# A change to a kernel

A Trainium2 kernel in Tile. Each change is traced through the code before it is run; then its result is given, and at the end why.

## The inputs

From the reference program:

~~~python
D_MODEL = 1024
BATCH = 1
SEQ = 512
DEPTH = 2
GRID_W = 64
CTX_LEN = 256
N_MIXERS = 3
N_HEADS = 16
N_KV_HEADS = 4
HEAD_DIM = 64
Q_PER_KV = N_HEADS // N_KV_HEADS
WINDOW = 128
ATTN_BLOCK = 128
ATTN_SCALE = HEAD_DIM ** -0.5
ROPE_BASE = 10000.0
ROPE_FREQS = HEAD_DIM // 4
CHUNK = 128
GMLP_WIDTH = D_MODEL
GMLP_GROUPS = 8
GMLP_GROUP_DIM = GMLP_WIDTH // GMLP_GROUPS
CONV_WIDTH = 3
N_EXPERTS = 16
N_EXPERT_GROUPS = 4
EXPERTS_PER_GROUP = N_EXPERTS // N_EXPERT_GROUPS
TOP_K = 2
D_EXPERT = 512
MOE_BLOCK = 128
ALPHA = (2 * DEPTH) ** 0.25
BETA = (8 * DEPTH) ** -0.25
LN_EPS = 1e-5
kernel_name = "hybrid_dit_interleaved_moe"
_drawn_inputs = setup_inputs
def setup_inputs(seed: int = 0) -> dict:
    key = jax.random.key(seed)
    keys = jax.random.split(key, 32)
    kgen = (keys[i] for i in range(32))
    D = D_MODEL
    def nrm(shape, scale):
        return jax.random.normal(next(kgen), shape, jnp.float32) * scale
    n_a = len(range(0, DEPTH, N_MIXERS))
    n_b = len(range(1, DEPTH, N_MIXERS))
    n_c = len(range(2, DEPTH, N_MIXERS))
    qkv_width = (N_HEADS + 2 * N_KV_HEADS) * HEAD_DIM
    return {
        "x": nrm((BATCH, SEQ, D), 1.0),
        "c": nrm((BATCH, D), 1.0),
        "ctx": nrm((BATCH, CTX_LEN, D), 1.0),
        "c_ctx": nrm((D,), 1.0),
        "w_mod": nrm((DEPTH, D, 6 * D), 0.5 * D ** -0.5),
        "b_mod": nrm((DEPTH, 6 * D), 0.02),
        "ln1_g": 1.0 + nrm((DEPTH, D), 0.02),
        "ln1_b": nrm((DEPTH, D), 0.02),
        "ln2_g": 1.0 + nrm((DEPTH, D), 0.02),
        "ln2_b": nrm((DEPTH, D), 0.02),
        "router_w": nrm((D, N_EXPERTS), D ** -0.5),
        "router_bias": nrm((N_EXPERTS,), 0.01),
        "moe_w1": nrm((DEPTH, N_EXPERTS, D, D_EXPERT), D ** -0.5),
        "moe_w3": nrm((DEPTH, N_EXPERTS, D, D_EXPERT), D ** -0.5),
        "moe_w2": nrm((DEPTH, N_EXPERTS, D_EXPERT, D), BETA * D_EXPERT ** -0.5),
        "a_w_qkv": nrm((n_a, D, qkv_width), D ** -0.5),
        "a_w_o": nrm((n_a, N_HEADS * HEAD_DIM, D), BETA * (N_HEADS * HEAD_DIM) ** -0.5),
        "a_sink": nrm((n_a, N_HEADS), 0.5),
        "b_w_in": nrm((n_b, D, 2 * GMLP_WIDTH), D ** -0.5),
        "b_b_in": nrm((n_b, 2 * GMLP_WIDTH), 0.02),
        "b_ln_g": 1.0 + nrm((n_b, GMLP_WIDTH), 0.02),
        "b_ln_b": nrm((n_b, GMLP_WIDTH), 0.02),
        "b_w_s": nrm((n_b, GMLP_GROUPS, CHUNK, CHUNK), 0.5 * CHUNK ** -0.5),
        "b_b_s": 1.0 + nrm((n_b, CHUNK, GMLP_GROUPS), 0.02),
        "b_w_out": nrm((n_b, GMLP_WIDTH, D), BETA * GMLP_WIDTH ** -0.5),
        "c_w_in": nrm((n_c, D, 3 * D), D ** -0.5),
        "c_w_conv": nrm((n_c, CONV_WIDTH, D), CONV_WIDTH ** -0.5),
        "c_w_out": nrm((n_c, D, D), BETA * D ** -0.5),
    }
def setup_inputs(seed=0):
    import zlib
    import numpy as np
    out = dict(_drawn_inputs(seed))
    spreads = {}
    factors = {'ctx': 5.907,
     'b_mod': 3.123,
     'a_sink': 64.0,
     'b_b_in': 8.0,
     'b_ln_g': 64.0,
     'b_ln_b': 64.0,
     'b_b_s': 38.935,
     'router_bias': 2.708}
    for name, (base, spread) in spreads.items():
        noise = np.random.default_rng([zlib.crc32(name.encode()), seed]).standard_normal(out[name].shape)
        drawn = base * np.exp(spread * noise) if base else spread * noise
        out[name] = jnp.asarray(drawn.astype(out[name].dtype))
    for name, factor in factors.items():
        out[name] = (out[name] * factor).astype(out[name].dtype)
    return out
~~~

## The kernel

This version passes the check below. Parts that the changes do not touch are left out, as marked.

~~~python
import math
from contextlib import ExitStack, contextmanager
import concourse.bass as bass
import concourse.tile as tile
from concourse import mybir
from concourse._compat import with_exitstack
F32 = mybir.dt.float32
F32R = mybir.dt.float32r
BF = mybir.dt.bfloat16
I32 = mybir.dt.int32
AF = mybir.ActivationFunctionType
OP = mybir.AluOpType
AX = mybir.AxisListType
ALPHA = 4.0 ** 0.25
EPS = 1e-5
D = 1024
T = 512
NT = 4
E = 16
NEG = -1.0e30
OOB = 16384.0
NS, NP, NU = 28, 12, 8
LOOK = 25
VIS = ([(-1, 64), (-1, 64), (4, 96), (0, 128), (8, 64), (5, 96), (6, 96), (9, 64), (7, 96), (1, 128), (10, 64), (11, 64),
# ... lines 25 to 27 left out
NOV = 10
NR = E - 2
def units_of(l):
    r, row = [], NOV * 128
    for v, (_, cap) in enumerate(VIS[l]):
        o = 0
        while o < cap:
            left = min(cap - o, 128 - row % 128)
            n = max(m for m in (128, 64, 32) if m <= left)
            r.append((v, o, n, row))
            o, row = o + n, row + n
    assert row % 128 == 0 and [u[2] for u in r[-2:]] == [64, 64]
    return r, row
UNITS = [units_of(l)[0] for l in range(2)]
ZR = [units_of(l)[1] - 128 for l in range(2)]
C_ID, C_COS, C_SIN, C_T16, C_PAIR, C_MISC, C_CAP, C_KEEP = 0, 128, 384, 640, 896, 912, 944, 1072
C_MP, C_MN, C_IOTA, C_TRI, C_SEL, C_SELX, C_END = 1072, 1200, 1328, 1456, 1584, 1712, 1840
def make_consts():
# ... lines 46 to 57 left out
    sgn = np.tile(np.concatenate([-np.ones(16), np.ones(16)]), 2)[None, :]
# ... lines 59 to 71 left out
    for l in range(2):
# ... lines 73 to 76 left out
        for v, (r, n) in enumerate(VIS[l]):
            k = NR + v if r < 0 else r
            cap[k], base[k] = n, first[v]
        a[:, C_CAP + 64 * l:C_CAP + 64 * l + E] = cap
# ... lines 81 to 83 left out
def hybrid_kernel(ctx: ExitStack, tc: tile.TileContext, A, out):
    nc = tc.nc
    V, SC, PE, GP, SP = nc.vector, nc.scalar, nc.tensor, nc.gpsimd, nc.sync
    cst = ctx.enter_context(tc.tile_pool(name="cst", bufs=1))
    S = ctx.enter_context(tc.tile_pool(name="s", bufs=NS))
    XP = ctx.enter_context(tc.tile_pool(name="xp", bufs=6))
    sm = ctx.enter_context(tc.tile_pool(name="sm", bufs=1))
    ps = ctx.enter_context(tc.tile_pool(name="ps", bufs=2, space=bass.MemoryType.PSUM))
    dr = ctx.enter_context(tc.tile_pool(name="dr", bufs=1, space=bass.MemoryType.DRAM))
    pass
    uid = [0]
    def nid():
        uid[0] += 1
        return uid[0]
    def slot(shape, dt=F32, nm="s"):
        return S.tile(shape, dt, name=f"{nm}{nid()}", tag="s")
    def xslot(shape, dt=F32, nm="x"):
        return XP.tile(shape, dt, name=f"{nm}{nid()}", tag="x")
    def pslot():
        return PP[0].tile([128, 640], F32, name=f"P{nid()}", tag="P")
    def hslot(shape, dt=F32, nm="h"):
        return PP[0].tile(shape, dt, name=f"{nm}{nid()}", tag="h")
    def uslot(shape, dt=F32, nm="u"):
        return PP[0].tile(shape, dt, name=f"{nm}{nid()}", tag="u")
    def psA():
        return ps.tile([128, 1024], F32, name=f"pa{nid()}", tag="A", bufs=2)
    def psB():
        return ps.tile([128, 512], F32, name=f"pb{nid()}", tag="B", bufs=2)
    def psT(dt=F32):
        return ps.tile([128, 512], dt, name=f"pt{nid()}", tag="T", bufs=2)
    def small(shape, dt=F32, nm="m", bufs=2):
        return sm.tile(shape, dt, name=f"{nm}_{nid()}", tag=nm, bufs=bufs)
    def tt2(shape, dt=F32, nm="t"):
        return sm.tile(shape, dt, name=f"{nm}_{nid()}", tag="t2", bufs=9)
    pieces = [("mod", 0, j) for j in range(16)]
    pieces += [("cT", 0), ("cT", 1)] + [("qkv", j) for j in range(4)]
    pieces += [("xT", j) for j in range(4)]
    pieces += [("qkv", j) for j in range(4, 12)]
    pieces += [("mt", 0, j) for j in range(16, 48)]
    for j in range(48):
        pieces += [("mt", 1, j)]
        if 20 <= j < 20 + 2 * NOV and j % 2:
            pieces += [("zero", (j - 20) // 2)]
    pieces += [("wo", j) for j in range(8)]
    def moe_pieces(l):
        r, us = [], UNITS[l]
        def use(v, js):
            r.extend(p for p in [("moe", l, v, j) for j in js] if p not in r)
        for i, (v, o, n, row) in enumerate(us):
            use(v, range(8))
            if i:
                use(us[i - 1][0], range(8, 12))
            if i == 1:
                use(v, range(8, 12))
        use(us[-1][0], range(8, 12))
        return r
    pieces += moe_pieces(0)
    pieces += [("winv", j) for j in range(8)] + [("winu", j) for j in range(8)]
    pieces += [("ws",)] + [("wout", j) for j in range(8)]
    pieces += moe_pieces(1)
    pos = {p: i for i, p in enumerate(pieces)}
    KSPLIT = ("qkv", "wo", "winv", "winu", "wout")
    raws, pairs, wdma = {}, {}, [None]
    issued, nsplit = [0], [0]
    LS, LR = [4], [8]
    limit = [pos["moe", 0, 2, 0]]
    regs = {}
    def issue(n):
        while issued[0] < min(n, limit[0]):
            p = pieces[issued[0]]
            if p[0] == "moe" and p[2] > 1:
                raws[p] = slot([128, 1024], F32, "ring")
                fetch(p[1], VIS[p[1]][p[2]][0], p[3], raws[p])
                issued[0] += 1
                continue
            if p[0] == "zero":
                with tc.issue_after(wdma[0].ins):
                    SP.dma_start(ydr[p[1] * 128:(p[1] + 1) * 128, :].rearrange("p (a b) -> p a b", b=128),
                                 zero[:, None, :].to_broadcast([128, D // 128, 128]))
                issued[0] += 1
                continue
            src = A[p[0]]
            for q in (p[1], NR + p[2], p[3]) if p[0] == "moe" else p[1:]:
                src = src[q]
            t = slot([128, 1024], F32, "raw")
            wdma[0] = SP.dma_start(t, src)
            raws[p] = t
            issued[0] += 1
    why = "an expert's number, and a count of blocks that the number of tokens bounds"
    def fetch(l, r, j, t):
        if (l, r) not in regs:
            regs[l, r] = nc.values_load(RT[l]["int"][0:1, r:r + 1], engines=[mybir.EngineType.SP], min_val=0,
                                        max_val=E - 1, skip_runtime_bounds_check_because=why)
        SP.dma_start(t, A["moe"][l, bass.ds(regs[l, r], 1), j].rearrange("a p n -> (a p) n"))
    def split(src):
        hi = slot([128, 1024], F32R, "wh")
        lo = slot([128, 1024], F32R, "wl")
        SC.copy(hi, src)
        V.tensor_sub(lo, src, hi.bitcast(F32))
        return hi, lo
    def ensure_split(n):
        while nsplit[0] < min(n, limit[0]):
            p = pieces[nsplit[0]]
            if p[0] not in KSPLIT:
                if p[0] == "zero":
                    issue(nsplit[0] + 1)
                elif nsplit[0] not in used:
                    return
            else:
                issue(nsplit[0] + 1)
                pairs[p] = split(raws[p])
            nsplit[0] += 1
    used = set()
    def raw(*p):
        i = pos[p]
        used.add(i)
        issue(i + 1)
        return raws[p]
    def hl(*p):
        ensure_split(pos[p] + 1)
        return pairs[p]
    def adv(*p):
        i = pos[p]
        issue(i + 1 + LR[0])
        ensure_split(i + 1 + LS[0])
        issue(i + 1 + LS[0] + LR[0])
    zero = cst.tile([128, 128], F32, name="zero")
    GP.memset(zero, 0.0)
    cols = cst.tile([128, 328], F32, name="cols")
    SP.dma_start(cols, A["cols"])
# ... lines 214 to 221 left out
    cc = cst.tile([128, C_KEEP], F32, name="cc")
    SP.dma_start(cc, A["consts"][:, :C_KEEP])
    issue(10)
    sinkv = cst.tile([128, 16], F32, name="sinkv")
    SP.dma_start(sinkv, A["sink"].to_broadcast([128, 16]))
    rb = cst.tile([128, 16], F32, name="rb")
    SP.dma_start(rb, A["rbias"].to_broadcast([128, 16]))
    onesf = cst.tile([128, 128], F32, name="onesf")
    GP.memset(onesf, 1.0)
    idf = cc[:, C_ID:C_ID + 128]
    cs = cst.tile([128, 8, 32], F32, name="cs")
    SC.activation(cs[:, :, 0:16], cvec[:, 0:8, None].to_broadcast([128, 8, 16]), AF.Silu)
    SC.activation(cs[:, :, 16:32], cvec[:, 8:16, None].to_broadcast([128, 8, 16]), AF.Silu)
    sel2 = cst.tile([128, 2], F32R, name="sel2")
    V.tensor_copy(sel2[:, 0:1], ct[:, C_SEL - C_KEEP:C_SEL - C_KEEP + 1])
    V.tensor_copy(sel2[:, 1:2], ct[:, C_SELX - C_KEEP:C_SELX - C_KEEP + 1])
    idr = cst.tile([128, 128], F32R, name="idr")
    V.tensor_copy(idr, idf)
    idb = cst.tile([128, 128], BF, name="idb")
    V.tensor_copy(idb, idf)
    mk = cst.tile([128, 2, 128], BF, name="mk")
    V.tensor_copy(mk.rearrange("p a b -> p (a b)"), ct[:, C_MP - C_KEEP:C_MP - C_KEEP + 256])
    iotab = cst.tile([128, 128], BF, name="iotab")
    V.tensor_copy(iotab, ct[:, C_IOTA - C_KEEP:C_IOTA - C_KEEP + 128])
    trib = cst.tile([128, 128], BF, name="trib")
    V.tensor_copy(trib, ct[:, C_TRI - C_KEEP:C_TRI - C_KEEP + 128])
    onesb = cst.tile([128, 128], BF, name="onesb")
    V.memset(onesb, 1.0)
    selr = cst.tile([128, 128], F32R, name="selr")
    V.tensor_copy(selr, ct[:, C_SEL - C_KEEP:C_SEL - C_KEEP + 128])
    nsink = cst.tile([128, 16], F32, name="nsink")
    V.tensor_scalar(nsink, sinkv, -1.0, None, op0=OP.mult)
    aux = cst.tile([128, 4, 4], BF, name="aux")
    GP.memset(aux, 0.0)
    V.tensor_copy(aux[:, :, 0], cc[:, C_MISC:C_MISC + 1].to_broadcast([128, 4]))
    V.tensor_copy(aux[:, :, 1], cc[:, C_MISC + 1:C_MISC + 5])
    GP.memset(aux[:, :, 2], 1.0)
    mdr = dr.tile([8, D], F32, name="mdr")
    hdr = dr.tile([T, D], F32, name="hdr")
    ydr = dr.tile([max(ZR) + 1, D], F32, name="ydr")
    for z in ZR:
        SP.dma_start(ydr[z:z + 1, :].rearrange("o (a b) -> (o a) b", b=128), zero[0:8, :])
    mcol = cst.tile([128, 16, 2], F32, name="mcol")
    mv = [cst.tile([128, 48], F32, name=f"mv{l}") for l in range(2)]
    gacc = {}
    def gemv(j):
        w = raw("mod", 0, j)
        if j % 4 == 0:
            gacc[0] = psB()
        p = gacc[0]
        c0 = (j // 2 % 2) * 256
        for k in range(4):
            PE.matmul(p[32 * k:32 * k + 32, c0:c0 + 256], cs[:, (j % 2) * 4 + k, :], w[:, k * 256:(k + 1) * 256],
                      start=(j % 2 == 0), stop=(j % 2 == 1), skip_group_check=True)
        adv("mod", 0, j)
        if j % 4 < 3:
            return
        n = j // 4
        ph = tt2([128, 512], F32R, "gph")
        pl = tt2([128, 512], F32R, "gpl")
        SC.copy(ph, p)
        V.tensor_sub(pl, p, ph.bitcast(F32))
        q = psT()
        for c in range(4):
            PE.matmul(q[:, 2 * c:2 * c + 2], ph[:, c * 128:(c + 1) * 128], sel2, start=(c == 0), stop=False,
                      skip_group_check=True)
            PE.matmul(q[:, 2 * c:2 * c + 2], pl[:, c * 128:(c + 1) * 128], sel2, start=False, stop=True,
                      skip_group_check=True)
        m = mcol[:, n * 4:n * 4 + 4, :]
        V.tensor_tensor(m, q[:, 0:8].rearrange("p (c t) -> p c t", t=2),
                        bcol[:, 0, n * 4:n * 4 + 4, None].to_broadcast([128, 4, 2]), op=OP.add)
        if n >= 2:
            V.tensor_scalar(m, m, 1.0, None, op0=OP.add)
    def gemt(l, j):
        w = raw("mt", l, j)
        if (j % 4 != 3 if l else j % 2):
            V.scalar_tensor_tensor(w, w, 1.0, srow[0], op0=OP.mult, op1=OP.mult, accum_out=mv[l][:, j:j + 1])
        else:
            GP.tensor_mul(w, w, srow[0])
            SC.activation(w, w, AF.Identity, accum_out=mv[l][:, j:j + 1])
        adv("mt", l, j)
        if j % 8 < 7:
            return
        i = j // 8
        m = mv[l][:, i * 8:i * 8 + 8]
        V.tensor_add(m, m, bcol[:, l, i * 8:i * 8 + 8])
        if i in (1, 4):
            V.tensor_scalar(m, m, 1.0, None, op0=OP.add)
        if i >= 2:
            q = psT()
            PE.transpose(q[0:8, 0:128], m, idf)
            r = tt2([8, 128], F32, "gr")
            SC.copy(r, q[0:8, 0:128])
            SC.dma_start(mdr[l * 4 + i - 2].rearrange("(a b) -> a b", b=128), r)
    def load_row(ap, nm="row", alloc=slot, q=SC):
        t = alloc([128, D], F32, nm)
        q.dma_start(t, ap.to_broadcast([128, D]))
        return t
    LS[0], LR[0] = 4, 14
    srow = []
    for j in range(16):
        gemv(j)
        if j == 11:
            srow.append(load_row(A["crow"], q=SP))
            SC.activation(srow[0], srow[0], AF.Silu)
    def hsplit(src, hi, lo, k, col, n):
        g, b = mcol[:, 8 + k, col:col + 1], mcol[:, k, col:col + 1]
        tmp = tt2([128, 512], F32, "ht")[:, :n]
        V.tensor_scalar(tmp, src, g, b, op0=OP.mult, op1=OP.add)
        SC.activation(hi, src, AF.Identity, bias=b, scale=g)
        V.tensor_sub(lo, tmp, hi.bitcast(F32))
    cT, hT = {}, {}
    att = ExitStack()
    PP = [att.enter_context(tc.tile_pool(name="ph", bufs=8))]
    for a in range(2):
        cr = raw("cT", a)
        hi, lo = slot([128, 4, 256], F32R, "cTh"), slot([128, 4, 256], F32R, "cTl")
        for k in range(4):
            hsplit(cr[:, k * 256:(k + 1) * 256], hi[:, k, :], lo[:, k, :], a * 4 + k, 1, 256)
            cT[a * 4 + k] = (hi[:, k, :], lo[:, k, :])
        adv("cT", a)
    for j in range(4):
        hl("qkv", j)
    for a in range(4):
        xr = raw("xT", a)
        hi, lo = hslot([128, 2, 512], F32R, "hTh"), hslot([128, 2, 512], F32R, "hTl")
        for k in range(2):
            hsplit(xr[:, k * 512:(k + 1) * 512], hi[:, k, :], lo[:, k, :], a * 2 + k, 0, 512)
            hT[a * 2 + k] = (hi[:, k, :], lo[:, k, :])
        issue(pos["xT", a] + 1 + LR[0])
    def proj(p, h, i, w, c):
        r = slice(i * 128, (i + 1) * 128)
        for j in range(4):
            wh, wl = hl(w, 4 * c + j)
            for kk in range(2):
                k = 2 * j + kk
                hh, hlo = h[k]
                o = slice(kk * 512, kk * 512 + 512)
                PE.matmul(p, hh[:, r], wh[:, o], start=(k == 0), stop=False)
                PE.matmul(p, hh[:, r], wl[:, o], start=False, stop=False)
                PE.matmul(p, hlo[:, r], wh[:, o], start=False, stop=(k == 7))
    def rope(p, t, nh):
# ... lines 364 to 383 left out
    def flush():
        while todo:
            todo.pop(0)()
    def kv_unit(i):
        p = psB()
        proj(p, hT if i < 4 else cT, i % 4, "qkv", 0)
        flush()
        if i < 4:
            kr = rope(p[:, :256], i, 4)
        else:
            kr = tt2([128, 512], F32, "rp1")[:, :256]
            V.tensor_copy(kr, p[:, 0:256])
        SC.copy(Vt[i // 3][:, i % 3, :], p[:, 256:512])
        kv_ = kr.rearrange("p (g d) -> p g d", d=64)[:, :, None, :].to_broadcast([128, 4, 2, 64])
        kh = tt2([128, 4, 2, 64], F32R, "kh")
        kl = tt2([128, 4, 2, 64], F32R, "kl")
        SC.copy(kh, kv_)
        V.tensor_tensor(kl, kv_, kh.bitcast(F32), op=OP.subtract)
        def tail():
            for s, src in ((0, kh), (1, kl)):
                pt = psT(F32R)
                for g in range(4):
                    PE.transpose(pt[:, g * 128:(g + 1) * 128], src[:, g].rearrange("p a d -> p (a d)"), idr)
                pv = pt.bitcast(F32).rearrange("p (g n) -> p g n", g=4)
                cp = SC.copy if s == 0 else V.tensor_copy
                if i < 4:
                    for b in range(2):
                        cp(kT[s][b][:, :, i * 128:(i + 1) * 128], pv[:, 2 * b:2 * b + 2])
                else:
                    cp(kTc[s][:, :, (i - 4) * 128:(i - 3) * 128], pv)
        todo.append(tail)
    LS[0], LR[0] = 4, 5
    for i in (4, 5, 0, 1, 2, 3):
        kv_unit(i)
    nmod = [16]
    def gem(n):
        for _ in range(n):
            if nmod[0] < 96:
                gemt(nmod[0] // 48, nmod[0] % 48)
                nmod[0] += 1
    def q_unit(c, t):
        p = psB()
        proj(p, hT, t, "qkv", 1 + c)
        flush()
        qr = rope(p, t, 8).rearrange("p (h d) -> p h d", d=64)
        qbs = []
        for s in range(2):
            qb = tt2([128, 4, 2, 64], F32R, "qb")
            SC.copy(qb[:, :, 0, :], qr[:, s * 4:s * 4 + 4])
            V.tensor_tensor(qb[:, :, 1, :], qr[:, s * 4:s * 4 + 4], qb[:, :, 0, :].bitcast(F32), op=OP.subtract)
            qbs.append(qb)
        qT[c, t] = slot([128, 8, 128], F32R, "qT")
        def tail():
            for s in range(2):
                pt = psT(F32R)
                for h in range(4):
                    PE.transpose(pt[:, h * 128:(h + 1) * 128], qbs[s][:, h].rearrange("p a d -> p (a d)"), idr)
                (SC.copy if s == 0 else V.tensor_copy)(qT[c, t][:, s * 4:s * 4 + 4, :],
                                                       pt.bitcast(F32).rearrange("p (g n) -> p g n", g=4))
        todo.append(tail)
    for c in range(2):
        adv("qkv", 4 * (c + 1) - 1)
        for t in range(4):
            q_unit(c, t)
            gem(4)
    flush()
    OT = {}
    LR[0] = 6
    def att_unit(t, p, prev):
        lo, hi = max(t - 1, 0), min(t + 2, 4)
        n = (hi - lo) * 128
        base = 512 - n
        tot = n + 256
        P = {}
        nm = small([128, 8], F32, "nm")
        sums = small([128, 8], F32, "sums")
        pv = att_pv(*prev) if prev else iter(())
        for j in range(8):
            g = p * 2 + j // 4
            q = qT[p, t][:, j, :]
            s2 = psA()
            PE.matmul(s2[:, base:512], q, kT[0][g // 2][:, g % 2, lo * 128:hi * 128], start=True, stop=False)
            PE.matmul(s2[:, base:512], q, kT[1][g // 2][:, g % 2, lo * 128:hi * 128], start=False, stop=False)
            PE.matmul(s2[:, 512:768], q, kTc[0][:, g, :], start=True, stop=False)
            PE.matmul(s2[:, 512:768], q, kTc[1][:, g, :], start=False, stop=True)
            if t > 0:
                PE.matmul(s2[:, base:base + 128], idb, mk[:, 0, :], start=False, stop=(t == 3))
            if t < 3:
                PE.matmul(s2[:, 384:512], idb, mk[:, 1, :], start=False, stop=True)
            reg = s2[:, base:768]
            P[j] = pslot()[:, :tot]
            V.tensor_scalar(P[j], reg, -0.125, nsink[:, p * 8 + j:p * 8 + j + 1], op0=OP.mult, op1=OP.min,
                            accum_out=nm[:, j:j + 1])
            SC.activation(P[j], P[j], AF.Exp, bias=nm[:, j:j + 1], scale=-1.0, accum_out=sums[:, j:j + 1])
            next(pv, None)
        es = small([128, 8], F32, "es")
        V.tensor_add(es, sinkv[:, p * 8:p * 8 + 8], nm)
        SC.activation(es, es, AF.Exp)
        V.tensor_add(es, sums, es)
        V.reciprocal(es, es)
        for _ in pv:
            pass
        return P, list(range(lo, hi)) + [4, 5], es
    def after(i, b, c=mybir.DependencyClass.NoSync):
        tc.add_manual_dep(i.ins, b.ins.name, mybir.DependencyInfo(
            c, mybir.DependencyReason.DATA), reason="order")
    def together(m, ready):
        after(m, ready, mybir.DependencyClass.Sync)
    def att_pv(t, p, P, kbs, es):
        po = psB()
        dg = [tt2([128, 4, 128], F32, "dg") for _ in range(2)]
        for a in range(2):
            gd = GP.tensor_tensor(dg[a], idf[:, None, :].to_broadcast([128, 4, 128]),
                                  es[:, a * 4:a * 4 + 4, None].to_broadcast([128, 4, 128]), op=OP.mult)
        nb = len(kbs)
        late = []
        for i, kb in enumerate(kbs):
# ... lines 501 to 508 left out
            def mm(i=i, kb=kb, tl=tl, cp=cp):
                m = []
                with tc.high_priority():
                    for a in range(2):
                        g = 2 * p + a
                        m.append(PE.matmul(po[a * 64:(a + 1) * 64, :], Vt[kb // 3][:, kb % 3, g * 64:(g + 1) * 64],
                                           tl[:, a, :], start=(i == 0), stop=(i == nb - 1), skip_group_check=True))
                together(m[0], cp)
# ... lines 517 to 533 left out
    PP[0] = att.enter_context(tc.tile_pool(name="pp", bufs=NP))
    prev = None
    for t in range(4):
        for p in range(2):
            cur = att_unit(t, p, prev)
            prev = (t, p) + cur
            gem(6)
    for _ in att_pv(*prev):
        pass
    gem(96)
    att.close()
    PP[0] = ctx.enter_context(tc.tile_pool(name="pu", bufs=NU))
    def ln_stats(z, w):
        st = small([128, 2, 6], F32, w + "st")
        for i in range(2):
            V.bn_stats(st[:, i, :], z[:, i * 512:(i + 1) * 512])
        return ln_rstd(st, w)
    def ln_rstd(st, w):
        mv = small([128, 2], F32, w + "mv")
        V.bn_aggr(mv, st)
        v = small([128, 3], F32, w + "nv")
        V.tensor_scalar(v[:, 0:1], mv[:, 1:2], EPS, None, op0=OP.add)
        y = newton([v[:, i:i + 1] for i in range(3)], w)
        nmr = small([128, 1], F32, w + "nm")
        V.scalar_tensor_tensor(nmr, mv[:, 0:1], -1.0, y, op0=OP.mult, op1=OP.mult)
        return y, nmr
    @contextmanager
    def in_order(*engines):
        traced = nc.cur_bb.bb.instructions
        n = len(traced)
        yield
        before = {}
        for i in traced[n:]:
            for e in engines:
                if i.engine == e.engine:
                    if e in before:
                        tc.add_manual_dep(i, before[e].name, mybir.DependencyInfo(
                            mybir.DependencyClass.NoSync, mybir.DependencyReason.DATA), reason="order")
                    before[e] = i
    def last_norm(l, X, py, gf):
        R = RT[l]
# ... lines 575 to 581 left out
        def rows(t, u, y):
            for n in range(2):
                PE.matmul(o[t][n], R["oT"][n * 64:n * 64 + 64, u, t * 128:(t + 1) * 128], y[n * 64:n * 64 + 64, :],
                          start=(u == 0), stop=(u == 1))
        for t in range(4):
            rows(t, 0, R["yp"])
        def add(t, n):
            ns = slice(n * 512, n * 512 + 512)
            V.scalar_tensor_tensor(X[t][:, ns], o[t][n], 1.0, X[t][:, ns], op0=OP.mult, op1=OP.add,
                                   accum_out=s[:, t, n:n + 1])
        def mean(t):
            V.tensor_scalar(nmu[:, t:t + 1], s[:, t, 0:1], s[:, t, 1:2], -1.0 / D, op0=OP.add, op1=OP.mult)
            for n in range(2):
                j = tt2([128, 512], F32, "sq")
                SC.activation(j, X[t][:, n * 512:n * 512 + 512], AF.Square, bias=nmu[:, t:t + 1],
                              accum_out=q[:, t, n:n + 1])
        def var(t):
            w = v[t // 2][:, 0, t % 2:t % 2 + 1]
            V.tensor_scalar(w, q[:, t, 0:1], q[:, t, 1:2], 1.0 / D, op0=OP.add, op1=OP.mult)
            V.tensor_scalar(w, w, EPS, None, op0=OP.add)
        def norm(i):
            var(2 * i)
            var(2 * i + 1)
            y = newton([v[i][:, k] for k in range(3)], "x", 2)
            nmr = small([128, 2], F32, "xm")
            V.tensor_mul(nmr, nmu[:, 2 * i:2 * i + 2], y)
            return y, nmr
# ... lines 609 to 618 left out
    def newton(v, w, n=1):
# ... lines 620 to 626 left out
        for i in range(3):
            if n == 1:
                V.scalar_tensor_tensor(u, y, v[i], y, op0=OP.mult, op1=OP.mult)
            else:
                V.tensor_mul(u, y, y)
                V.tensor_mul(u, u, v[i])
# ... lines 633 to 635 left out
    RT = {}
    NG = [ZR[l] // 128 + 1 - NOV for l in range(2)]
    def ln1_rows(l):
        ga = load_row(mdr[l * 4:l * 4 + 1, :], alloc=uslot)
        g1 = load_row(A["ln1_g"][l:l + 1, :], alloc=uslot)
        b1 = load_row(A["ln1_b"][l:l + 1, :], alloc=uslot)
        SC.mul(g1, g1, ALPHA)
        SC.mul(b1, b1, ALPHA)
# ... lines 644 to 656 left out
        R = {}
# ... lines 658 to 661 left out
        V.tensor_copy(R["be"], q[:, 0:16])
# ... lines 663 to 682 left out
        def logits():
            pt = psT()
            for k in range(4):
                PE.transpose(pt[:, k * 128:(k + 1) * 128], x[:, n * 512 + k * 128:n * 512 + (k + 1) * 128], idf)
            zt = tt2([128, 512], F32, "zt")
            SC.copy(zt, pt)
            for k in range(4):
                PE.matmul(lg[:, t * 16:(t + 1) * 16], zt[:, k * 128:(k + 1) * 128], RT[l]["rwg"][:, n * 4 + k, :],
                          start=(t + n + k == 0), stop=(n + k == 4), skip_group_check=True)
        return logits
    def route(l, s):
        R = RT[l]
# ... lines 695 to 698 left out
        def order(v, n, r, a, b):
            vj = v[:, :, None, :].to_broadcast([128, n, 4, 4])
            vi = v[:, :, :, None].to_broadcast([128, n, 4, 4])
            V.tensor_tensor(a, vj, vi, op=OP.is_equal)
            V.tensor_tensor(a, a, pair[:, None, :, :].to_broadcast([128, n, 4, 4]), op=OP.mult)
            V.tensor_tensor(b, vj, vi, op=OP.is_gt)
            V.tensor_add(a, a, b)
            V.tensor_reduce(r, a, axis=AX.X, op=OP.add)
# ... lines 707 to 727 left out
    def plan(l):
        R = RT[l]
# ... lines 730 to 765 left out
        def places():
            kr = R["kr"] = small([128, 4, 16], F32, "pkr", 1)
            V.tensor_copy(kr[:, :, NR:], R["key"][:, :, NR:])
            for i in range(2):
                ts = slice(2 * i, 2 * i + 2)
                q = tt2([128, 2, NR, NR], F32, "pq")
                V.tensor_tensor(q, R["key"][:, ts, None, :NR].to_broadcast([128, 2, NR, NR]),
                                pm[:, None].to_broadcast([128, 2, NR, NR]), op=OP.mult)
                V.tensor_reduce(kr[:, ts, :NR], q, axis=AX.X, op=OP.add)
        def rows():
            def al(x):
                return x[:, None, :].to_broadcast([128, 4, 16])
# ... lines 778 to 789 left out
            Q = small([128, 4, 16], F32, "pQ", 1)
# ... lines 791 to 824 left out
    def tokens(gi, hot, n):
        p = psB()
        for i in range(n):
            for t in range(4):
                oh = small([128, 128], BF, "oh", 6)
                hot(oh, i, t)
                PE.matmul(p[:, i * 4:i * 4 + 4], oh, aux[:, t, :], start=(i == 0 and t == 0), stop=(t == 3),
                          skip_group_check=True)
        r = small([128, NOV, 4], F32, "sr")[:, :n]
        V.tensor_copy(r.rearrange("p a b -> p (a b)"), p[:, :n * 4])
        ix = small([128, NOV], F32, "six")[:, :n]
        iv = small([128, NOV], F32, "siv")[:, :n]
        V.scalar_tensor_tensor(ix, r[:, :, 1], 128.0, r[:, :, 0], op0=OP.mult, op1=OP.add)
        V.tensor_scalar(iv, r[:, :, 2], -OOB, OOB, op0=OP.mult, op1=OP.add)
        return V.tensor_add(gi, ix, iv)
    def slots(l, g0, g1):
        R = RT[l]
        def hot(oh, i, t):
            r0 = (NOV + g0 + i) * 128
            for v, (r, cap) in enumerate(VIS[l]):
                a = next(row for w, o, n, row in UNITS[l] if w == v)
                c0, c1 = max(a, r0), min(a + cap, r0 + 128)
                if c0 < c1:
                    k = R["key"][:, t, NR + v:NR + v + 1] if r < 0 else R["kr"][:, t, r:r + 1]
                    V.tensor_scalar(oh[:, c0 - r0:c1 - r0], iotab[:, :c1 - c0], k, -float(c0 - a), op0=OP.subtract,
                                    op1=OP.is_equal)
        return tokens(R["gi"][:, g0:g1], hot, g1 - g0)
    last = [None]
    def gather(gi, xg=None):
        if xg is None:
            xg = uslot([128, D], F32, "xg")
        GP.memset(xg, 0.0)
        last[0] = GP.indirect_dma_start(out=xg, out_offset=None, in_=hdr,
                                        in_offset=bass.IndirectOffsetOnAxis(ap=gi, axis=0),
                                        bounds_check=T - 1, oob_is_err=False)
        return xg
    def to_xT(l, xg, xt=None):
        xt = xt or uslot([128, 8, 128], F32, "xt")
        for a in range(2):
            pt = psT()
# ... lines 865 to 867 left out
            for k in range(4):
# ... lines 869 to 871 left out
                if a:
                    SC.activation(o, i, AF.Identity, bias=b, scale=g)
                else:
                    V.tensor_scalar(o, i, g, b, op0=OP.mult, op1=OP.add)
        return xt
    def parts(n, p):
        if n == 128:
            return [p[:, h * 512:h * 512 + 512] for h in range(2)]
        return [p[h * n:h * n + n, :n * 8] for h in range(128 // n)]
    def gemm1(n, xt, c, get, adv):
        p = psA() if n == 128 else psB()
        to = parts(n, p)
        for k in range(8):
            w = get(k).rearrange("p (m h c) -> p h m c", m=2, h=len(to))
            for h, o in enumerate(to):
                PE.matmul(o.rearrange("p (m c) -> p m c", m=2), xt[:, k, c:c + n], w[:, h], start=(k == 0), stop=(k == 7),
                          skip_group_check=True)
            adv()
        return p if n == 128 else p[:, :n * 8]
    def glu(n, p, s=None):
        m = 2 if n == 128 else 1
        c = 128 if n == 32 else 256
        s = s or tt2([128, m, c], F32, "si")
        pv = p.rearrange("p (h c) -> p h c", h=m)
        SC.activation(s, pv[:, :, :c], AF.Silu)
        V.tensor_mul(s, s, pv[:, :, c:])
        return s
    def to_hT(n, s, hh=None):
        pt = psT()
        m = n // 32
        sv = s.rearrange("p h c -> p (h c)")
        for k in range(m):
            PE.transpose(pt[:, k * 128:(k + 1) * 128], sv[:, k * 128:(k + 1) * 128], idf)
        hh = hh or tt2([128, m * 128], F32, "hh")
        SC.copy(hh, pt[:, :m * 128])
        if n == 64:
            return [hh[:, f % 2 * 128 + f // 2 * 64:f % 2 * 128 + f // 2 * 64 + 64] for f in range(4)]
        return [hh[:, f * n:(f + 1) * n] for f in range(4)]
    def gemm2(n, ht, get, adv):
        py = psA() if n == 128 else psB()
        to = parts(n, py)
        for f in range(4):
            w = get(8 + f).rearrange("p (h c) -> p h c", h=len(to))
            for h, o in enumerate(to):
                PE.matmul(o, ht[f], w[:, h], start=(f == 0), stop=(f == 3), skip_group_check=True)
            adv()
        return py if n == 128 else py[:, :n * 8]
    def store(n, row, py, gf, ys=None):
        ys = ys or uslot([128, n * 8], F32, "ys")
        V.tensor_mul(ys, py, gf[n])
        if n == 128:
            GP.dma_start(ydr[row:row + 128, :], ys)
        else:
            for h in range(128 // n):
                GP.dma_start(ydr[row:row + n, h * n * 8:(h + 1) * n * 8], ys[h * n:h * n + n, :])
    def last_slots(l):
        R = RT[l]
# ... lines 929 to 937 left out
                                op0=OP.is_equal)
                oh = oh.rearrange("p a b -> p (a b)")
                PE.transpose(pt[:, t * 128:(t + 1) * 128], oh, idf)
                PE.matmul(q[:, u:u + 1], oh, R["gl"][:, u, t:t + 1], start=(u + t == 0), stop=(t == 3),
                          skip_group_check=True)
            SC.copy(R["oT"][:, u, :], pt)
        V.tensor_copy(R["gs"], q[:, 0:2])
    def collect(l, a, alloc):
        R = RT[l]
        for t in range(4):
            R["y", t, a] = alloc([128, D], F32, "y")
            GP.indirect_dma_start(out=R["y", t, a], out_offset=None, in_=ydr[:ZR[l] + 1, :],
                                  in_offset=bass.IndirectOffsetOnAxis(ap=R["row"][:, a, t:t + 1], axis=0),
                                  bounds_check=ZR[l], oob_is_err=False)
    def combine(l, a, X):
        R = RT[l]
        for t in range(4):
            V.scalar_tensor_tensor(X[t], R["y", t, a], R["g"][:, a, t:t + 1], X[t], op0=OP.mult, op1=OP.add)
    def moe(l, rest, X):
        R = RT[l]
        gfr = mdr[l * 4 + 3:l * 4 + 4, :]
        gf = {128: load_row(gfr, alloc=xslot)}
        gs = xslot([128, 768], F32, "gfs")
        gf[64], gf[32] = gs[:, :512], gs[:, 512:]
        for n in (64, 32):
            for h in range(128 // n):
                SC.dma_start(gf[n][h * n:h * n + n, :], gfr[:, h * n * 8:(h + 1) * n * 8].to_broadcast([n, n * 8]))
        xg = {}
        slots(l, 0, 1)
        xg[0] = gather(R["gi"][:, 0:1])
        places, rows, gates = plan(l)
        places()
        listed = slots(l, 1, 4)
        for g in (1, 2):
            xg[g] = gather(R["gi"][:, g:g + 1])
        first = pos["moe", l, 0, 0]
        limit[0] = len(pieces) if l else pos["winu", 0]
        done = [0]
        units = UNITS[l]
        n = len(units)
        xt = {0: to_xT(l, xg[0])}
        pend = None
        def stage(i):
            v = units[i][0]
            lastuse = i + 1 == n or units[i + 1][0] != v
            def adv():
                if lastuse:
                    done[0] += 1
                    issue(first + done[0] + LOOK)
            return lambda j: raw("moe", l, v, j), adv
        def fin():
            i, ht = pend
            py = gemm2(units[i][2], ht, *stage(i))
            if i < n - 2:
                store(units[i][2], units[i][3], py, gf)
            elif i == n - 2:
                R["yp"] = slot([128, 512], F32, "ys")
                V.scalar_tensor_tensor(R["yp"], py, R["gs"][:, 0:1], gf[64], op0=OP.mult, op1=OP.mult)
            return py
        for i, (v, o, m, row) in enumerate(units):
            g, c = row // 128 - NOV, row % 128
            p = gemm1(m, xt[g], c, *stage(i))
            s = glu(m, p)
            if i == 0:
                with tc.issue_after(rows().ins):
                    rest(0, 4)
            if c == 0 and 2 < g + 2 < NG[l]:
                xg[g + 2] = gather(R["gi"][:, g + 2:g + 3])
            if c + m == 128 and g + 1 < NG[l]:
                if g:
                    xt[g + 1] = to_xT(l, xg[g + 1])
                else:
                    with tc.issue_after(listed.ins):
                        xt[g + 1] = to_xT(l, xg[g + 1])
                if g and g + 3 < NG[l]:
                    slots(l, g + 3, g + 4)
            if i == n // 2:
# ... lines 1015 to 1019 left out
            if i == n - 2:
                collect(l, 1, uslot)
                collect(l, 0, slot)
            if i == n - 1:
                combine(l, 1, X)
            pend = (i, to_hT(m, s))
            if c + m == 128 and g == 1:
                more(l, gf)
        py = fin()
        combine(l, 0, X)
        limit[0] = len(pieces) if l else pos["moe", 1, 2, 0]
        return py, gf[64]
    def more(l, gf):
        R = RT[l]
        nb, cb = R["nb"], R["cb"]
        n = nc.values_load(R["int"][0:1, NR:], min_val=0, max_val=NOV, skip_runtime_bounds_check_because=why)
        ys = uslot([128, D], F32, "ys")
        xg = uslot([128, D], F32, "xg")
        xt = uslot([128, 8, 128], F32, "xt")
        pre = [slot([128, 1024], F32, "over") for _ in range(3)]
        e16 = cc[:, C_MISC + 8:C_MISC + 8 + NOV]
        cum, sh = small([128, 16], F32, "oc", 1), [128, NOV, 16]
        one, eo = small(sh, F32, "oo", 1), small([128, NOV], F32, "oe", 1)
        ko, off = small([128, 4, NOV], F32, "ok", 1), small([128, 16], F32, "of", 1)
        oi, oj = small([128, NOV], I32, "oi", 1), small([128, NOV], I32, "oj", 1)
        def lists():
            buf = tt2([128, 256], F32, "pq").rearrange("p (a b) -> p a b", b=16)
# ... lines 1047 to 1049 left out
            V.tensor_reduce(cum, q, axis=AX.X, op=OP.add)
            q = buf[:, :NOV, :]
            V.tensor_tensor(q, cum[:, None, :].to_broadcast(sh), e16[:, :, None].to_broadcast(sh), op=OP.is_le)
            V.tensor_reduce(eo, q, axis=AX.X, op=OP.add)
# ... lines 1054 to 1058 left out
            V.scalar_tensor_tensor(off, off, -128.0, cb[:, 0, :], op0=OP.mult, op1=OP.add)
            q = buf[:, :NOV, :]
            V.tensor_tensor(q, one, off[:, None, :].to_broadcast(sh), op=OP.mult)
            V.tensor_reduce(eo, q, axis=AX.X, op=OP.add)
            V.scalar_tensor_tensor(eo, e16, 128.0, eo, op0=OP.mult, op1=OP.add)
            for t in range(4):
                q = buf[:, :NOV, :]
                V.tensor_tensor(q, one, R["key"][:, t, None, :].to_broadcast(sh), op=OP.mult)
                V.tensor_reduce(ko[:, t, :], q, axis=AX.X, op=OP.add)
            V.tensor_tensor(ko, ko, eo[:, None, :].to_broadcast([128, 4, NOV]), op=OP.subtract)
            def hot(oh, i, t):
                V.tensor_scalar(oh, iotab, ko[:, t, i:i + 1], None, op0=OP.is_equal)
            tokens(oj, hot, NOV)
        def block(i):
            gather(oj[:, i:i + 1], xg)
            e = nc.values_load(oi[0:1, i:i + 1], engines=[mybir.EngineType.SP], min_val=0, max_val=E - 1,
                               skip_runtime_bounds_check_because=why)
            src = A["moe"][l, bass.ds(e, 1)].rearrange("a j p n -> (a j) p n")
            def get(j):
                SP.dma_start(pre[j % 3], src[j])
                return pre[j % 3]
            to_xT(l, xg, xt)
            s = glu(128, gemm1(128, xt, 0, get, lambda: None), si)
            py = gemm2(128, to_hT(128, s, hh), get, lambda: None)
            store(128, i * 128, py, gf, ys)
        si, hh = tt2([128, 2, 256], F32, "si"), tt2([128, 512], F32, "hh")
        with tc.If(n > 0):
            lists()
            block(0)
            for i in range(1, NOV):
                with tc.If(n > i):
                    block(i)
    def mix_out(l, name, X, lh):
# ... lines 1092 to 1098 left out
        for n in range(2):
            for t in range(4):
# ... lines 1101 to 1103 left out
                if n:
                    x = X[t]
                    rstd, nmr = ln_rstd(st[:, t], "a")
                    def sig(t=t, rstd=rstd, nmr=nmr):
                        R = RT[l]
                        u = small([128, 16], F32, "ru")
                        V.scalar_tensor_tensor(u, R["se"], nmr, R["be"], op0=OP.mult, op1=OP.add)
                        V.scalar_tensor_tensor(u, lg[:, t * 16:(t + 1) * 16], rstd, u, op0=OP.mult, op1=OP.add)
                        return SC.activation(s[:, t, :], u, AF.Sigmoid)
# ... lines 1113 to 1115 left out
            adv(name, 4 * n + 3)
        issue(pos["moe", l, 2, 0])
        RT[l]["s"] = s
        route(l, s)
        def rest(t0, t1):
            for t in range(t0, t1):
                V.tensor_mul(X[t], X[t], g1)
                V.tensor_add(X[t], X[t], b1)
# ... lines 1124 to 1128 left out
    py, gf = moe(0, rest, X0)
    binv = load_row(A["binv"], alloc=uslot)
    X = X0
    lg2 = load_row(A["ln2_g"][0:1, :], alloc=uslot)
    lb2 = load_row(A["ln2_b"][0:1, :], alloc=uslot)
    for j in range(4):
        hl("winv", j)
    gc = small([128, 8], F32, "gc2", 1)
    bc = small([128, 8], F32, "bc2", 1)
# ... lines 1138 to 1143 left out
    def pre(t):
        x = X[t]
        ts = slice(t * 128, (t + 1) * 128)
        for a in range(2):
# ... lines 1148 to 1152 left out
            for k in range(4):
                kk = a * 4 + k
                o, i = tmp[:, k * 128:(k + 1) * 128], pt[:, k * 128:(k + 1) * 128]
                if k > 3:
                    SC.activation(o, i, AF.Identity, bias=bc[:, kk:kk + 1], scale=gc[:, kk:kk + 1])
                else:
                    V.tensor_scalar(o, i, gc[:, kk:kk + 1], bc[:, kk:kk + 1], op0=OP.mult, op1=OP.add)
            for b in range(2):
# ... lines 1161 to 1167 left out
    def vhalf(t, n):
        ns = slice(n * 512, n * 512 + 512)
        p = psB()
        proj(p, gk, t, "winv", n)
        v = vv[t][:, ns]
        V.tensor_add(v, p, binv[:, ns])
        SC.activation(v, v, AF.Gelu_apprx_tanh)
    def vnorm(t):
        v = vv[t]
        rstd, nmr = ln_stats(v, "c")
        SC.activation(v, v, AF.Identity, bias=nmr, scale=rstd)
    for t, (y, nmr) in zip((0, 2), last_norm(0, X, py, gf)):
        for i in range(2):
            SC.activation(X[t + i], X[t + i], AF.Identity, bias=nmr[:, i:i + 1], scale=y[:, i:i + 1])
    with in_order(V, SC):
        pre(0)
        pre(1)
        vhalf(0, 0)
        pre(2)
        vhalf(1, 0)
        pre(3)
        vhalf(2, 0)
        for j in range(4, 8):
            hl("winv", j)
        vhalf(3, 0)
    LS[0], LR[0] = 0, 4
    adv("winv", 7)
    for t in range(4):
        vhalf(t, 1)
        vnorm(t)
    bsr = load_row(A["bs"], alloc=uslot)
    wsr = raw("ws")
    p = psA()
    for n in range(2):
        PE.matmul(p[:, n * 512:n * 512 + 512], onesf, wsr[:, n * 512:n * 512 + 512], start=True, stop=True)
    bs = uslot([128, D], F32, "bs")
    for f in range(8):
        fs = slice(f * 128, f * 128 + 128)
        V.scalar_tensor_tensor(bs[:, fs], p[:, fs], gcol[:, 8 + f:9 + f], bsr[:, fs], op0=OP.mult, op1=OP.add)
    LS[0], LR[0] = 2, 4
    gated = []
    for f in range(8):
        wh, wl = hl("winu", f)
        p = psB()
        for k in range(8):
            ws = slice(k * 128, k * 128 + 128)
            PE.matmul(p, wh[:, ws], gk[k][0], start=(k == 0), stop=False)
            PE.matmul(p, wh[:, ws], gk[k][1], start=False, stop=False)
            PE.matmul(p, wl[:, ws], gk[k][0], start=False, stop=(k == 7))
        adv("winu", f)
        uT = tt2([128, 512], F32, "uT")
        SC.activation(uT, p, AF.Gelu_apprx_tanh, bias=binu[:, f:f + 1])
        p = psT()
        for t in range(4):
            PE.matmul(p[:, t * 128:(t + 1) * 128], vv[t][:, f * 128:(f + 1) * 128],
                      wsr[:, f * 128:(f + 1) * 128], start=(t == 0), stop=(t == 3), skip_group_check=True)
        tm = tt2([128, 512], F32, "sg")
        V.scalar_tensor_tensor(tm.rearrange("p (t n) -> p t n", t=4), p.rearrange("p (t n) -> p t n", t=4),
                               gcol[:, f:f + 1], bs[:, None, f * 128:(f + 1) * 128].to_broadcast([128, 4, 128]),
                               op0=OP.mult, op1=OP.add)
        V.tensor_mul(tm, tm, uT)
        gp = slot([128, 2, 512], F32R, "gp")
        SC.copy(gp[:, 0, :], tm)
        V.tensor_sub(gp[:, 1, :], tm, gp[:, 0, :].bitcast(F32))
        gated.append(gp)
    rest = mix_out(1, "wout", X, lambda t, c, s: gated[c][:, s, t * 128:(t + 1) * 128])
    py, gf = moe(1, rest, X)
    g2 = load_row(A["ln2_g"][1:2, :])
    b2 = load_row(A["ln2_b"][1:2, :])
    for t, (y, nmr) in zip((0, 2), last_norm(1, X, py, gf)):
        for i in range(2):
            x = X[t + i]
            SC.activation(x, x, AF.Identity, bias=nmr[:, i:i + 1], scale=y[:, i:i + 1])
            V.tensor_mul(x, x, g2)
            (GP if t == 0 else V).tensor_add(x, x, b2)
            SP.dma_start(out[0, (t + i) * 128:(t + i + 1) * 128, :], x)
def host_arrays(inputs):
    import numpy as np
    g = {k: np.asarray(v) for k, v in inputs.items() if not k.startswith("c_w_")}
    r = {}
    c = np.ascontiguousarray
    r["x"] = c(g["x"][0].reshape(4, 128, D))
    r["xT"] = c(g["x"][0].T.reshape(4, 2, 128, T).transpose(0, 2, 1, 3).reshape(4, 128, 1024))
    r["cT"] = c(g["ctx"][0].T.reshape(2, 4, 128, 256).transpose(0, 2, 1, 3).reshape(2, 128, 1024))
    w = g["w_mod"].reshape(2, 2, 4, 128, 24, 256).transpose(0, 4, 1, 3, 2, 5)
    r["mod"] = c(w.reshape(2, 48, 128, 1024)[:1, :16])
    r["mt"] = c(g["w_mod"].transpose(0, 2, 1).reshape(2, 48, 128, 1024))
    r["crow"] = c(g["c"])
    ln = np.stack([g["ln1_g"], g["ln1_b"], g["ln2_g"], g["ln2_b"]], 1)
# ... lines 1257 to 1274 left out
    w = g["b_w_in"][0].reshape(8, 128, 2048)
    r["winu"] = c(w[:, :, :1024].reshape(8, 128, 8, 128).transpose(2, 1, 0, 3).reshape(8, 128, 1024))
    r["winv"] = c(w[:, :, 1024:].reshape(4, 2, 128, 2, 512).transpose(3, 0, 2, 1, 4).reshape(8, 128, 1024))
    r["binv"] = c(g["b_b_in"][:, 1024:])
    r["ws"] = c(g["b_w_s"][0].transpose(2, 0, 1).reshape(128, 1024))
    r["bs"] = c(g["b_b_s"][0].T.reshape(1, 1024))
    r["wout"] = c(g["b_w_out"][0].reshape(4, 2, 128, 2, 512).transpose(3, 0, 2, 1, 4).reshape(8, 128, 1024))
    r["consts"] = make_consts()
    return r
def kernel(**inputs):
    import concourse.bacc as _bacc
    from concourse.bass_utils import run_bass_kernel_spmd as _run
    nc = _bacc.Bacc("TRN2", target_bir_lowering=False, num_devices=1)
    arrays = host_arrays(inputs)
    A = {k: nc.dram_tensor("in_" + k, a.shape, mybir.dt.from_np(a.dtype), kind="ExternalInput").ap()
         for k, a in arrays.items()}
    out = nc.dram_tensor("out_x", (1, T, D), F32, kind="ExternalOutput").ap()
    with tile.TileContext(nc, schedule_with_timeline_sim=True) as tc:
        hybrid_kernel(tc, A, out)
    r = _run(nc, [{"in_" + k: a for k, a in arrays.items()}], core_ids=[0])
    return r.results[0]["out_x"]
~~~

## The check

Each version is built for the chip and then run in the instruction-level simulator with its race detector on. The run must end, and the outputs must be finite and agree with the reference within bounds. A version can fail by a data race, a semaphore race, a deadlock, NaN or inf, wrong values, a read of memory that it has not written, or a refusal by the build. The simulator fills memory that was never written with NaN and refuses most reads of bytes that still belong to an earlier tile. Tile gives a tile its slot at its first write; tiles of one tag take their slots in the order in which the code first writes them, while other ready work may be reordered; a deadlock over slots is found when the kernel is built.

## Change 1, to the kernel above

~~~diff
--- before.py
+++ after.py
@@ -120,10 +120,10 @@
     pieces += [("xT", j) for j in range(4)]
     pieces += [("qkv", j) for j in range(4, 12)]
     pieces += [("mt", 0, j) for j in range(16, 48)]
-    for j in range(48):
+    for j in range(32):
         pieces += [("mt", 1, j)]
-        if 20 <= j < 20 + 2 * NOV and j % 2:
-            pieces += [("zero", (j - 20) // 2)]
+        if 8 <= j < 8 + 2 * NOV and j % 2:
+            pieces += [("zero", (j - 8) // 2)]
     pieces += [("wo", j) for j in range(8)]
     def moe_pieces(l):
         r, us = [], UNITS[l]
@@ -138,8 +138,10 @@
         use(us[-1][0], range(8, 12))
         return r
     pieces += moe_pieces(0)
-    pieces += [("winv", j) for j in range(8)] + [("winu", j) for j in range(8)]
-    pieces += [("ws",)] + [("wout", j) for j in range(8)]
+    pieces += [("winv", j) for j in range(8)] + [("ws",)]
+    for j in range(8):
+        pieces += [("winu", j), ("mt", 1, 32 + 2 * j), ("mt", 1, 33 + 2 * j)]
+    pieces += [("wout", j) for j in range(8)]
     pieces += moe_pieces(1)
     pos = {p: i for i, p in enumerate(pieces)}
     KSPLIT = ("qkv", "wo", "winv", "winu", "wout")
@@ -257,6 +259,7 @@
     V.tensor_copy(aux[:, :, 1], cc[:, C_MISC + 1:C_MISC + 5])
     GP.memset(aux[:, :, 2], 1.0)
     mdr = dr.tile([8, D], F32, name="mdr")
+    sdr = dr.tile([1, D], F32, name="sdr")
     hdr = dr.tile([T, D], F32, name="hdr")
     ydr = dr.tile([max(ZR) + 1, D], F32, name="ydr")
     for z in ZR:
@@ -294,7 +297,7 @@
             V.tensor_scalar(m, m, 1.0, None, op0=OP.add)
     def gemt(l, j):
         w = raw("mt", l, j)
-        if (j % 4 != 3 if l else j % 2):
+        if (j % 4 != 3 if l and j < 32 else j % 2):
             V.scalar_tensor_tensor(w, w, 1.0, srow[0], op0=OP.mult, op1=OP.mult, accum_out=mv[l][:, j:j + 1])
         else:
             GP.tensor_mul(w, w, srow[0])
@@ -324,6 +327,7 @@
         if j == 11:
             srow.append(load_row(A["crow"], q=SP))
             SC.activation(srow[0], srow[0], AF.Silu)
+            SC.dma_start(sdr, srow[0][0:1, :])
     def hsplit(src, hi, lo, k, col, n):
         g, b = mcol[:, 8 + k, col:col + 1], mcol[:, k, col:col + 1]
         tmp = tt2([128, 512], F32, "ht")[:, :n]
@@ -418,7 +422,7 @@
     nmod = [16]
     def gem(n):
         for _ in range(n):
-            if nmod[0] < 96:
+            if nmod[0] < 80:
                 gemt(nmod[0] // 48, nmod[0] % 48)
                 nmod[0] += 1
     def q_unit(c, t):
@@ -445,7 +449,7 @@
         adv("qkv", 4 * (c + 1) - 1)
         for t in range(4):
             q_unit(c, t)
-            gem(4)
+            gem(2)
     flush()
     OT = {}
     LR[0] = 6
@@ -971,7 +975,7 @@
         for g in (1, 2):
             xg[g] = gather(R["gi"][:, g:g + 1])
         first = pos["moe", l, 0, 0]
-        limit[0] = len(pieces) if l else pos["winu", 0]
+        limit[0] = len(pieces) if l else pos["ws",]
         done = [0]
         units = UNITS[l]
         n = len(units)
@@ -1205,6 +1209,7 @@
         fs = slice(f * 128, f * 128 + 128)
         V.scalar_tensor_tensor(bs[:, fs], p[:, fs], gcol[:, 8 + f:9 + f], bsr[:, fs], op0=OP.mult, op1=OP.add)
     LS[0], LR[0] = 2, 4
+    srow[0] = load_row(sdr, alloc=uslot)
     gated = []
     for f in range(8):
         wh, wl = hl("winu", f)
@@ -1214,6 +1219,8 @@
             PE.matmul(p, wh[:, ws], gk[k][0], start=(k == 0), stop=False)
             PE.matmul(p, wh[:, ws], gk[k][1], start=False, stop=False)
             PE.matmul(p, wl[:, ws], gk[k][0], start=False, stop=(k == 7))
+        for j in range(2):
+            gemt(1, 32 + 2 * f + j)
         adv("winu", f)
         uT = tt2([128, 512], F32, "uT")
         SC.activation(uT, p, AF.Gelu_apprx_tanh, bias=binu[:, f:f + 1])
~~~

### Trace

1. Hunks in diff order.
 - `pieces`: layer 1 `mt` is cut to 32 there, and the zero blocks start at j=8.
 - `ws` moves ahead of `winu`; two `mt` pieces follow each `winu`; `wout` comes after.
 - New DRAM tile `sdr` [1,1024].
 - `gemt` engine choice for j≥32.
 - `SC.dma_start(sdr, srow[0][0:1, :])`.
 - `gem` bound 80, and `gem(2)` in the q loop.
 - `limit` in `moe(0)` becomes `pos["ws",]`.
 - `srow[0] = load_row(sdr, alloc=uslot)`, one slot of tag `u`.
 - Two `gemt(1, 32+2f+j)` per `winu` trip: tags `s`, `t2`, PSUM `T`.

2. Zero blocks: are all ten still written? Odd j from 9 to 27 gives (9-8)//2=0, then 1, up to (27-8)//2=9. That is ten blocks of 128 rows, rows 0 to 1279 of `ydr`, each once. All j are below 32, and `wdma[0]` is set by earlier weight DMAs. The overflow blocks stored by `more` come later in the program and are tracked through the same `ydr` tile. Covered.

3. Counts in `gem`. `nmod` starts at 16. Eight `q_unit` calls at `gem(2)` reach 32; eight attention units at `gem(6)` reach 80. Index 79 is `gemt(1, 31)`. `gem(96)` then does nothing. Layer 0 ends at 47, inside attention, and the third group of six starts at 44. Its rows in `mdr` are written before `att.close()`, while `ln1_rows` is defined only after that. The winu loop adds 32+2f+j: f=0 gives 32, 33; f=3 gives 38, 39; f=7 gives 46, 47. All 48 columns of `mv[1]` are produced exactly once.

4. Walk of `ensure_split`: can it stop at an unused piece and leave `hl` without a pair? `hl("winu", 0)` meets `ws` first; `wsr = raw("ws")` has put it in `used`. Then winu 0 is split. With i = pos of winu f, `gemt` marks i+1 and i+2 used through `raw`. `adv("mt",1,33+2f)` calls `ensure_split(i+2+1+2)`, which passes both, splits i+3 = winu f+1, and returns at the unused i+4. So winu f+1 has its pair before `hl` asks for it. At f=7, i+3 and i+4 are wout 0 and 1, both split. In the first `gemt` of a trip (pos i+1), `ensure_split` stops at i+2, not yet used, and harmlessly returns. No `KeyError` in `pairs`.

5. `limit` and `moe(0)`. The old bound `pos["winu",0]` let eight winv pieces in; `pos["ws",]` lies right after winv 7, so the same eight are let in. After `moe(0)` the limit is `pos["moe",1,2,0]`, beyond all new pieces. `adv("winv", 7)` with LS 0, LR 4 issues ws, winu 0, mt 32, mt 33.

6. Slots of tag `s` (28): do the extra raws close a cycle? At f=6, after the second `gemt`, the issue runs through i+8. Raws not yet consumed are i+4..i+8, five. The winu 7 pair takes 2, ws 1, `gp` 0 to 5 takes 6. `gk`'s allocation is left out; hi and lo of eight [128,512] fp32 blocks fill eight slots of 4 KiB. That is 22. Even four more for `vv`, should it sit in this tag, give 26. At f=7, the matmuls that read `gk` and the winu 7 pair are written before `gemt`, so those can be released without a new slot. Remaining: ws 1, `gp` 7, wout pairs 4, wout raws 4, which is 16, or 20 with `vv`. Each mt raw is released by its own `gemt`, which asks for no slot of `s` before finishing its product. At f=0 the figure is 8+1+2+5=16, also below 28. No cycle.

7. Tag `u` (8 slots): is there a place for the new `srow`? `bsr` has its last use in the loop that writes `bs`, before the load. `binv` is last read by `vhalf`, printed above. Living on are `bs`, perhaps four `vv`, and `srow`: six. `lg2` and `lb2` have unseen readers, but even both kept make eight. The load is written after these earlier readers. Fits.

8. Bytes of `sdr`: who writes them first? At j==11 `SC.activation(srow[0], srow[0], AF.Silu)` is followed by the DMA from row 0 of that tile. The row was broadcast to all partitions, so row 0 is the whole vector after Silu. `load_row` broadcasts [1,1024] to 128 partitions with no second Silu. Completion of a DMA is not implied by the ScalarE queue; the Trainium skill says that the completion semaphore gives the order. Here Tile's tracking of `sdr` as one tile puts a wait between store and load. The first `srow` slot cannot be reused before that store either, because the DMA is one of its accessors. Python's `srow[0]` is rebound before the first late `gemt`, so the stale tile is not read.

9. Engines in the late `gemt`. Even j takes `GP.tensor_mul` on SBUF operands, then an ACT Identity with `accum_out`; odd j takes VectorE. No GpSimd operand lies in PSUM. At j=39 and 47, `q = psT()` is written by PE and read by `SC.copy`, then released before the spatial `p = psT()`; two buffers exist. The winu accumulation sits in a `B` tile, a separate bank, so the transpose does not touch its `has_written` bits. `r` uses `t2` and is released by its DMA to `mdr`, with no dependency on `uT` or `sg`.

10. Late outputs: `mv[1]` columns 32 to 47 and `mdr` rows 6 and 7. Are any read before the winu loop? Printed readers: `gfr = mdr[l*4+3]` in `moe(1)` (row 7) is after the loop. `ga` in `ln1_rows(1)` reads row 4, written at j=23, in attention. The preparation of `R` for layer 1 (`rwg`, `se`, `be`) presumably uses columns 32 to 39; its call and body are left out. The places left are `mix_out` (after the loop for layer 1), part of `moe`, and the lines around `gc`/`bc`. The `gc`/`bc` names suggest the first two groups, j below 16. The printed lines show no early reader; this stays open.

11. Weighing: steps 2 to 9 close. The riskiest new access is the read of modulation groups 4 and 5 by layer 1; the printed reader `gfr` follows j=47, and an early preparation of the layer 1 router would read unwritten columns (a G), which no printed line shows. Slots have room on every counted trip. The forecast is a pass.

Verdict before the run: it passes the check (chance of passing: 77 in 100).

### Result

The version passed the check. It also gave the right result on a Trainium2 chip.

## Why change 1 passed

A near version deadlocked:

~~~text
DeadlockException: Deadlock detected!
Tile raw1467_7108 (needed by I-7109, InstDMACopy from kernel.py::171) is waiting for a slot of tag 's' of pool 's' (bufs=28); all of that tag's slots are held by gh1356_6513, gh1358_6515, gh1360_6517, gh1362_6519, gl1357_6514, gl1359_6516, gl1361_6518, gl1363_6520, raw1422_6874, raw1423_6876, raw1424_6878, raw1425_6880, raw1455_7084, raw1456_7086, raw1457_7088, raw1458_7090, raw1459_7092, raw1460_7094, raw1461_7096, raw1462_7098, raw1463_7100, raw1464_7102, raw1465_7104, raw1466_7106, v1364_6521, v1365_6522, v1366_6523, v1367_6524.
If the tiles on a line above must be live at the same time, raise bufs= for their tag or give some of them another tag.
[cut]
~~~

From that version to this one:

~~~diff
--- before.py
+++ after.py
@@ -139,8 +139,8 @@
         return r
     pieces += moe_pieces(0)
-    pieces += [("winv", j) for j in range(8)]
+    pieces += [("winv", j) for j in range(8)] + [("ws",)]
     for j in range(8):
         pieces += [("winu", j), ("mt", 1, 32 + 2 * j), ("mt", 1, 33 + 2 * j)]
-    pieces += [("ws",)] + [("wout", j) for j in range(8)]
+    pieces += [("wout", j) for j in range(8)]
     pieces += moe_pieces(1)
     pos = {p: i for i, p in enumerate(pieces)}
@@ -976,5 +976,5 @@
             xg[g] = gather(R["gi"][:, g:g + 1])
         first = pos["moe", l, 0, 0]
-        limit[0] = len(pieces) if l else pos["winu", 0]
+        limit[0] = len(pieces) if l else pos["ws",]
         done = [0]
         units = UNITS[l]
@@ -1220,7 +1220,7 @@
             PE.matmul(p, wh[:, ws], gk[k][1], start=False, stop=False)
             PE.matmul(p, wl[:, ws], gk[k][0], start=False, stop=(k == 7))
-        adv("winu", f)
         for j in range(2):
             gemt(1, 32 + 2 * f + j)
+        adv("winu", f)
         uT = tt2([128, 512], F32, "uT")
         SC.activation(uT, p, AF.Gelu_apprx_tanh, bias=binu[:, f:f + 1])
~~~

The weak place is `wsr = raw("ws")`, written before the winu loop: `raw` calls `issue(i + 1)`, which fetches every earlier piece as well. Here `[("ws",)]` follows winv 7, so `adv("winv", 7)` with LS 0, LR 4 fetches only ws, winu 0, mt 32 and mt 33, and `raw("ws")` adds nothing.

In the near version ws stood behind 24 pieces. Its `adv` fetched four (likely raw1422 to raw1425); `raw("ws")` then asked for 21 more. The message's holders add up: gh 4, gl 4, v 4, raws 4 + 12, which is 28. raw1467 is the thirteenth of those 21, and ws is the last.

Likely why none frees, by Tile's first-write order within a tag: winu's split tiles queue behind these raws in tag `s`, and the gh and gl tiles wait for winu's matmuls. The v tiles wait for matmuls with `wsr`. The mt raws need `srow[0]`, whose slot in tag `u` comes after `bs`, and `bs` needs the product of `wsr`.

The limit hunk follows the move: both versions stop after winv 7. Swapping `adv` and `gemt` does not add those 21 fetches.

The trace in hindsight. Step 5 with step 6 decided it: ws is the first piece after winv 7, and the counts stay under 28. Neither step says that `raw("ws")` would fetch everything ahead of ws, which is the hazard itself.

Step 6 is low where it says "At f=0 the figure is 8+1+2+5=16": the message shows four v tiles in tag `s`, so it is 20. Its 26 at f=6 and 20 at f=7 already allow for them, and its guess of eight `gk` slots is confirmed by the gh and gl names.

Step 10 rested on left-out lines; the pass settles that no reader met unwritten modulation values. Step 7's "perhaps four `vv`" is settled too: they are not in tag `u`.

To carry over. When pieces are reordered in a prefetch list whose fetch takes everything up to the requested index, check each early request such as `raw("ws")` against its new position, and count the slots held by pieces fetched ahead whose readers come later.
